# A change to a kernel

A Trainium2 kernel in Tile. Each change is traced through the code before it is run; then its result is given, and at the end why.

## The inputs

From the reference program:

~~~python
D_MODEL = 1024
BATCH = 1
SEQ = 1024
DEPTH = 1
GRID_W = 64
CTX_LEN = 256
N_HEADS = 16
N_KV_HEADS = 4
HEAD_DIM = 64
KV_REP = N_HEADS // N_KV_HEADS
ATTN_W = N_HEADS * HEAD_DIM
KV_W = N_KV_HEADS * HEAD_DIM
Q_BLOCK = 128
ROPE_THETA = 10000.0
ROPE_AXIS_DIM = HEAD_DIM // 2
D_SSM = D_MODEL // 2
SSM_GROUP = 16
N_SSM_GROUPS = D_SSM // SSM_GROUP
SSM_STATE = 64
DT_MIN = 1e-3
DT_MAX = 1e-1
D_FF = 4 * D_MODEL
NORM_EPS = 1e-6
OFF_Q = 0
OFF_K = OFF_Q + ATTN_W
OFF_V = OFF_K + KV_W
OFF_U = OFF_V + KV_W
OFF_GA = OFF_U + D_SSM
OFF_GS = OFF_GA + D_MODEL
W_IN_COLS = OFF_GS + D_MODEL
kernel_name = 'hybrid_s5_gqa_gated_dit_block'
~~~

## The kernel

This version passes the check below. Parts that the changes do not touch are left out, as marked.

~~~python
from contextlib import ExitStack
import numpy as np
import concourse.bass as bass
import concourse.tile as tile
from concourse import mybir
from concourse._compat import with_exitstack
F32 = mybir.dt.float32
F32R = mybir.dt.float32r
I32 = mybir.dt.int32
AF = mybir.ActivationFunctionType
OP = mybir.AluOpType
AX = mybir.AxisListType
PSUM = bass.MemoryType.PSUM
DRAM = bass.MemoryType.DRAM
D = 1024
SEQ = 1024
CTX = 256
NH, NKV, HD = 16, 4, 64
DSSM = 512
NG, PS, GH = 32, 64, 16
DFF = 4096
EPS = 1e-6
GRID_W = 64
def rope_tables():
    half = 16
    inv = (np.float32(10000.0) ** (-np.arange(half, dtype=np.float32) / np.float32(half))).astype(np.float32)
    tok = np.arange(SEQ)
    row = (tok // GRID_W).astype(np.float32)
    col = (tok % GRID_W).astype(np.float32)
    cos = np.zeros((SEQ, 64), np.float32)
    sin = np.zeros((SEQ, 64), np.float32)
    for a, pos in enumerate((row, col)):
        ang = (pos[:, None] * inv).astype(np.float32)
        for h in range(2):
            sl = slice(a * 32 + h * 16, a * 32 + h * 16 + 16)
            cos[:, sl] = np.cos(ang)
            sin[:, sl] = np.sin(ang) * (-1.0 if h == 0 else 1.0)
    t = np.stack([cos, sin]).astype(np.float32).reshape(2, 128, 8, 64)
    return np.ascontiguousarray(t)
@with_exitstack
def block_kernel(ctx, tc, io, out, dbg=None):
    nc = tc.nc
    V, S, G, T = nc.vector, nc.scalar, nc.gpsimd, nc.tensor
    LD = nc.sync
    def pool(name, **kw):
        p = tc.tile_pool(name=name, bufs=1, **kw)
        return p
    def dump(name, ap):
        if dbg is not None:
            dbg(nc, name, ap)
    def rows(ap, r):
        while len(ap.shape) > 1:
            ap = ap[0]
        return ap.rearrange("(k p) -> k p", p=r)
    def bcast_rows(ap, n, parts=128):
        while len(ap.shape) > 1:
            ap = ap[0]
        return bass.AP(tensor=ap.tensor, offset=ap.offset, ap=[[0, parts], [1, n]])
    cst = ctx.enter_context(pool("cst"))
    wp = ctx.enter_context(pool("wp"))
    dr = ctx.enter_context(pool("dr", space=DRAM))
    ident = cst.tile([128, 128], F32, name="ident")
    V.memset(ident, 1.0)
    G.affine_select(ident, ident, pattern=[[1, 128]], compare_op=OP.is_equal, fill=0.0, base=0,
                    channel_multiplier=-1)
    w_in = io["w_in"][0]
    w_mod = io["w_mod"][0]
    R_C, R_B, R_G1, R_G2, R_B1, R_GLU = 0, 16, 64, 72, 80, 112
    NR = 116
    cnt = {"n": 0}
    def wload(src, shape):
        raw = wp.tile([128, 1024], F32, name="wr", tag="wr", bufs=3)
        LD.dma_start(raw[:, :int(np.prod(shape))].rearrange("p (a b) -> p a b", a=shape[0]), src)
        return raw
    def wtile(src, shape, scale_row=None, low=None, raw=None):
        n = int(np.prod(shape))
        if raw is None:
            raw = wload(src, shape)
        H = wp.tile([128, 1024], F32R, name="wH", tag="wH", bufs=4)
        L = wp.tile([128, 1024], F32R, name="wL", tag="wL", bufs=4)
        if scale_row is not None:
            sr = scale_row if shape[0] == 1 else scale_row[:, None, :].to_broadcast([128, shape[0], shape[1]])
            rr = raw[:, :n] if shape[0] == 1 else raw[:, :n].rearrange("p (a b) -> p a b", a=shape[0])
            V.tensor_tensor(rr, rr, sr, op=OP.mult)
        S.activation(H[:, :n], raw[:, :n], AF.Copy)
        (low or G).tensor_tensor(L[:, :n], raw[:, :n], H[:, :n], op=OP.subtract)
        return H, L
    def mm3(ps, pairs):
        n = len(pairs)
        for i, (lH, lL, rH, rL) in enumerate(pairs):
            T.matmul(ps, lH, rH, start=i == 0, stop=False)
            T.matmul(ps, lH, rL, start=False, stop=False)
            T.matmul(ps, lL, rH, start=False, stop=i == n - 1)
    def rsqrt(y, v, tmp):
        V.tensor_scalar(y.bitcast(I32), v.bitcast(I32), -0.5, 1597463007.0, op0=OP.mult, op1=OP.add)
        for _ in range(3):
            V.tensor_tensor(tmp, y, y, op=OP.mult)
            V.scalar_tensor_tensor(tmp, tmp, -0.5, v, op0=OP.mult, op1=OP.mult)
            V.scalar_tensor_tensor(y, tmp, 1.5, y, op0=OP.add, op1=OP.mult)
    hp_ = pool("hp", reuse_waits="tile")
    hpool = hp_.__enter__()
    sq_ = pool("sq", side="right", reuse_waits="tile")
    sq = sq_.__enter__()
    psA_ = pool("psA", space=PSUM, reuse_waits="tile")
    psA = psA_.__enter__()
    def mmb():
        return psA.tile([128, 512], F32, name="mm", tag="mm", bufs=3)
    def six():
        cnt["n"] ^= 1
        return mmb() if cnt["n"] else psA.tile([128, 512], F32, name="s", tag="s", bufs=3)
    def trb():
        return psA.tile([128, 512], F32, name="tr", tag="tr", bufs=2)
    hH = {}
    hL = {}
    def h_tiles(p, f):
        n = 512 if f < 2 else 256
        for k in range(8):
            hH[f, k] = p.tile([128, n], F32R, name=f"hH{f}{k}")
            hL[f, k] = p.tile([128, n], F32R, name=f"hL{f}{k}")
    h_tiles(hpool, 0)
    def h_l(t, k):
        f, i = (t // 4, t % 4) if t < 8 else (2, t - 8)
        return hH[f, k][:, i * 128:(i + 1) * 128], hL[f, k][:, i * 128:(i + 1) * 128]
    def chunk(c0, mid=None):
        ws = []
        for kp in range(4):
            if kp == 3 and mid:
                mid()
            src = w_in[kp * 256:(kp + 1) * 256, c0:c0 + 512].rearrange("(a p) n -> p a n", p=128)
            ws.append(wtile(src, (2, 512)))
        return ws
    def units(ws, ts, n=512, wide=False):
        pss = [(six() if wide else mmb()) for _ in ts]
        per = 8 // len(ws)
        w = 1024 // per
        for k in range(8):
            wH, wL = ws[k // per]
            o = slice((k % per) * w, (k % per) * w + n)
            for ps, t in zip([ps[:, :n] for ps in pss], ts):
                lH, lL = h_l(t, k)
                T.matmul(ps, lH, wH[:, o], start=k == 0, stop=False)
                T.matmul(ps, lL, wH[:, o], start=False, stop=False)
                T.matmul(ps, lH, wL[:, o], start=False, stop=k == 7)
        return pss
    a0_ = pool("a0", reuse_waits="tile")
    ptp = a0_.__enter__()
    pm_ = pool("pm", side="right", reuse_waits="tile")
    pm = pm_.__enter__()
    st_ = pool("st", side="right", reuse_waits="tile")
    st = st_.__enter__()
    rw = pm.tile([128, 128], F32, name="rw")
    x_in = io["x"][0].rearrange("(c t) d -> t c d", t=8)
    c_in = io["ctx"][0].rearrange("(c t) d -> t c d", t=8)
    NC_ = 32
    def pp(name, shape=(128, NC_), dt=F32, p=None):
        return (p or sq).tile(list(shape), dt, name=name)
    xt = {}
    def load_x(t, p, tag, bufs):
        x = p.tile([128, 1024], F32, name=tag, tag=tag, bufs=bufs)
        if t < 8:
            LD.dma_start(x, x_in[t])
        else:
            j = t - 8
            for q in range(4):
                LD.dma_start(x[32 * q:32 * q + 32], c_in[4 * j + q])
        xt[t] = x
    prow = pp("prow", (32, 3, 128), p=pm)
    ldt = pp("ldt", (32, 2), p=pm)
    dprow = pp("dprow", (16, 32), p=pm)
    load_x(0, ptp, "x0", 4)
    LD.dma_start(rw[R_C:R_C + 8], rows(io["c"], 128))
    LD.dma_start(rw[R_C + 8:R_C + 16], rows(io["c_ctx"], 128))
    LD.dma_start(rw[R_B:R_B + 48], rows(io["b_mod"], 128))
    LD.dma_start(rw[R_G1:R_G1 + 8], rows(io["norm1_g"], 128))
    LD.dma_start(rw[R_G2:R_G2 + 8], rows(io["norm2_g"], 128))
    LD.dma_start(rw[R_B1:R_B1 + 32], rows(io["b_mlp1"], 128))
    LD.dma_start(rw[R_GLU:R_GLU + 4], rows(io["b_glu"], 128))
    LD.dma_start(prow[:, 0, :], io["ssm_lambda_re"][0].rearrange("d (q r) p -> (d q) (r p)", r=2))
    LD.dma_start(prow[:, 1, :], io["ssm_lambda_im"][0].rearrange("d (q r) p -> (d q) (r p)", r=2))
    LD.dma_start(ldt, io["ssm_log_dt"][0].rearrange("d (q r) -> (d q) r", r=2))
    LD.dma_start(dprow, rows(io["ssm_d"], 32))
    for t in (1, 2, 3):
        load_x(t, ptp, "x0", 4)
    ssx = cst.tile([128, 10], F32, name="ssx")
    rsx = cst.tile([128, 10], F32, name="rsx")
    tsx = cst.tile([128, 10], F32, name="tsx")
    def tiles_of(f):
        return range(4 * f, 4 * f + 4) if f < 2 else range(8, 10)
    def norm_sq(f):
        for t in tiles_of(f):
            junk = st.tile([128, 1024], F32, name="junk", tag="junk", bufs=1)
            S.activation(junk, xt[t], AF.Square, accum_out=ssx[:, t:t + 1])
    def norm_x(f, sq=True):
        tiles = tiles_of(f)
        a, b = tiles[0], tiles[-1] + 1
        if sq:
            norm_sq(f)
        V.tensor_scalar(ssx[:, a:b], ssx[:, a:b], 1.0 / D, EPS, op0=OP.mult, op1=OP.add)
        rsqrt(rsx[:, a:b], ssx[:, a:b], tsx[:, a:b])
        for t in tiles:
            V.tensor_scalar(xt[t], xt[t], rsx[:, t:t + 1], None, op0=OP.mult)
    norm_sq(0)
    man_ = tc.manual_schedule(engines={mybir.EngineType.PE, mybir.EngineType.DVE})
    man_.__enter__()
    pt = trb()
    T.transpose(pt[:, :NR], rw[:NR], ident[:NR, :NR])
    cols = cst.tile([128, NR], F32, name="cols")
    V.tensor_copy(cols, pt[:, :NR])
    sil = cst.tile([128, 16], F32, name="sil")
    onec = cst.tile([128, 1], F32, name="onec")
    V.memset(onec, 1.0)
    S.activation(sil, pt[:, R_C:R_C + 16], AF.Silu)
    silz = ptp.tile([128, 8, 32], F32, name="silz")
    V.memset(silz, 0.0)
    V.tensor_copy(silz[:, :, 0:2], sil.rearrange("p (w k) -> p k w", w=2))
    def x_tr(f, k):
        p = trb()
        for i, t in enumerate(tiles_of(f)):
            T.transpose(p[:, i * 128:(i + 1) * 128], xt[t][:, k * 128:(k + 1) * 128], ident)
        return p
    def modulate(f, steps=0):
        n = 128 * len(tiles_of(f))
        w = 1 if f == 2 else 0
        for k in range(8):
            p = x_tr(f, k)
            S.activation(hH[f, k], p[:, :n], AF.Identity, bias=shc[:, k, w:w + 1], scale=scc[:, k, w:w + 1])
            hf = st.tile([128, 512], F32, name="hf", tag="hf", bufs=4)
            V.tensor_scalar(hf[:, :n], p[:, :n], scc[:, k, w:w + 1], shc[:, k, w:w + 1], op0=OP.mult, op1=OP.add)
            (V if k % 2 else G).tensor_tensor(hL[f, k], hf[:, :n], hH[f, k], op=OP.subtract)
            later(steps)
    shc = cst.tile([128, 8, 2], F32, name="shc")
    scc = cst.tile([128, 8, 2], F32, name="scc")
    x0T = [ptp.tile([128, 512], F32, name=f"x0T{k}") for k in range(8)]
    m1 = {}
    sel = ptp.tile([128, 4], F32, name="sel")
    iv = ident.rearrange("p (a s m) -> p a s m", a=2, s=2)
    V.tensor_tensor(sel.rearrange("p (s m) -> p s m", s=2), iv[:, 0, :, 0:2], iv[:, 1, :, 0:2], op=OP.add)
    def mod1(q, kk):
        if kk == 0:
            m1[q] = psA.tile([128, 512], F32, name="s", tag="s", bufs=3)
        w = st.tile([128, 1024], F32, name="xt", tag="xt", bufs=4) if kk else \
            wp.tile([128, 1024], F32, name="wr", tag="wr", bufs=3)
        wv = w.rearrange("p (a s n) -> p a s n", a=2, s=2)
        src = w_mod[kk * 256:(kk + 1) * 256, 0:2048].rearrange("(a p) (s n) -> p a s n", p=128, s=2)
        for a in range(2):
            LD.dma_start(wv[:, a], src[:, a, :, q * 256:(q + 1) * 256])
        for a in range(2):
            for sc in range(2):
                j = 32 * (2 * a + sc)
                T.matmul(m1[q][j:j + 32, :256], silz[:, 2 * kk + a, :], wv[:, a, sc, :],
                         start=kk == 0, stop=kk == 3, tile_position=(0, j))
    def mod1_cols(q):
        m1s = ptp.tile([128, 256], F32, name="m1s", tag="m1s", bufs=2)
        S.activation(m1s, m1[q][:, :256], AF.Copy)
        m1t = psA.tile([128, 512], F32, name="s", tag="s", bufs=3)
        for i in range(2):
            T.matmul(m1t[:, i * 4:(i + 1) * 4], m1s[:, i * 128:(i + 1) * 128], sel, start=True, stop=True)
        m1v = m1t[:, :8].rearrange("p (i s m) -> p s i m", i=2, s=2)
        ks = slice(2 * q, 2 * q + 2)
        for sc, dst in enumerate((shc, scc)):
            b0 = R_B + 8 * sc + 2 * q
            V.tensor_tensor(dst[:, ks], m1v[:, sc], cols[:, b0:b0 + 2][:, :, None].to_broadcast([128, 2, 2]),
                            op=OP.add)
        V.scalar_tensor_tensor(scc[:, ks], scc[:, ks], 1.0,
                               cols[:, R_G1 + 2 * q:R_G1 + 2 * q + 2][:, :, None].to_broadcast([128, 2, 2]),
                               op0=OP.add, op1=OP.mult)
        for k in (2 * q, 2 * q + 1):
            S.activation(hH[0, k], x0T[k], AF.Identity, bias=shc[:, k, 0:1], scale=scc[:, k, 0:1])
            V.tensor_scalar(x0T[k], x0T[k], scc[:, k, 0:1], shc[:, k, 0:1], op0=OP.mult, op1=OP.add)
            (G if k % 2 else V).tensor_tensor(hL[0, k], x0T[k], hH[0, k], op=OP.subtract)
    ga_d = dr.tile([8, 128, 1024], F32, name="ga_d")
    gs_d = dr.tile([8, 128, 1024], F32, name="gs_d")
    def gate_load(i):
        c0 = 2048 + 128 * i
        return wtile(w_in[:, c0:c0 + 128].rearrange("(a p) n -> p a n", p=128), (8, 128))
    def gate_half(i, gw, f, o=None):
        wH, wL = gw[i]
        ps = mmb()
        mm3(ps, [(wH[:, k * 128:(k + 1) * 128], wL[:, k * 128:(k + 1) * 128], hH[f, k], hL[f, k]) for k in range(8)])
        o = sp.tile([128, 512], F32, name="go", tag="go", bufs=2) if o is None else o
        S.activation(o, ps, AF.Sigmoid)
        dst = (ga_d if i < 8 else gs_d)[i % 8]
        LD.dma_start(dst[:, f * 512:(f + 1) * 512], o)
    ws_u, acc = [], []
    def w_u(q):
        ws_u.append(wtile(w_in[q * 256:(q + 1) * 256, 1536:2048].rearrange("(a p) n -> p a n", p=128), (2, 512)))
    def u_part(q, t):
        if q == 0:
            acc.append(mmb() if t < 3 else psA.tile([128, 512], F32, name="s", tag="s", bufs=3))
        wH, wL = ws_u[q]
        for k in (2 * q, 2 * q + 1):
            o = slice((k % 2) * 512, (k % 2) * 512 + 512)
            lH, lL = h_l(t, k)
            T.matmul(acc[t], lH, wH[:, o], start=k == 0, stop=False)
            T.matmul(acc[t], lL, wH[:, o], start=False, stop=False)
            T.matmul(acc[t], lH, wL[:, o], start=False, stop=k == 7)
    def x0_tr(k):
        S.activation(x0T[k], x_tr(0, k), AF.Copy)
    class Later:
        def __init__(self, e):
            self.e = e
        def __getattr__(self, nm):
            return lambda *a, **k: put_off.append((getattr(self.e, nm), a, k))
    def later(n):
        for _ in range(min(n, len(put_off))):
            fn, a, k = put_off.pop(0)
            fn(*a, **k)
    put_off = []
    W = Later(V)
    V.tensor_copy(prow[:, 2, :].rearrange("q (r p) -> q r p", r=2), ldt[:, :, None].to_broadcast([32, 2, 64]))
    ptr = trb()
    for i in range(3):
        T.transpose(ptr[:, 32 * i:32 * i + 32], prow[:, i, :], ident[:32, :32])
    T.transpose(ptr[:32, 96:112], dprow, ident[:16, :16])
    lam = pp("lam", (128, 3, NC_), p=pm)
    W.tensor_copy(lam, ptr[:, :96].rearrange("p (a b) -> p a b", a=3))
    dcol = pp("dcol", (32, 16), p=pm)
    W.tensor_copy(dcol, ptr[:32, 96:112])
    lre, lim, ldtc = lam[:, 0, :], lam[:, 1, :], lam[:, 2, :]
    deye = pp("deye", (32, 16, GH))
    e16 = pp("e16", (32, GH), p=pm)
    W.tensor_tensor(e16, ident[:32, 0:16], ident[:32, 16:32], op=OP.add)
    W.tensor_tensor(deye, dcol[:, :, None].to_broadcast([32, 16, GH]), e16[:, None, :].to_broadcast([32, 16, GH]),
                    op=OP.mult)
    MAGIC = 12582912.0
    NA = 11
    tmps = [pp(f"tp{i}", (128, NA, NC_), p=pm) for i in range(4)]
    itmp = pp("itp", (128, 4, NC_), dt=I32, p=pm)
    def vexp(o, x, m):
        xc, n, r, q = [t[:, :m] for t in tmps]
# ... lines 331 to 341 left out
    def vsincos(sn, cs, x):
# ... lines 343 to 354 left out
        W.tensor_tensor(sn, sn, r, op=OP.mult)
        W.tensor_tensor(sn, sn, r, op=OP.add)
        W.tensor_scalar(cs, h2, -1.0 / 3628800.0, None, op0=OP.mult)
        for cf in (1 / 40320.0, -1 / 720.0, 1 / 24.0, -0.5):
            W.scalar_tensor_tensor(cs, cs, cf, h2, op0=OP.add, op1=OP.mult)
        W.tensor_scalar(cs, cs, 1.0, None, op0=OP.add)
        W.tensor_scalar(t, k, 0.25, MAGIC, op0=OP.mult, op1=OP.add)
        W.tensor_scalar(t, t, -MAGIC, None, op0=OP.add)
        W.scalar_tensor_tensor(k, t, -4.0, k, op0=OP.mult, op1=OP.add)
        W.scalar_tensor_tensor(t, k, -1.0, k, op0=OP.mult, op1=OP.max)
        W.tensor_scalar(r, t, -1.0, 1.0, op0=OP.mult, op1=OP.add)
        W.tensor_scalar(t, t, -1.0, 2.0, op0=OP.mult, op1=OP.add)
        W.tensor_tensor(k, k, t, op=OP.mult)
        W.tensor_tensor(h2, cs, k, op=OP.mult)
        W.tensor_tensor(t, sn, k, op=OP.mult)
        W.tensor_tensor(cs, cs, r, op=OP.mult)
        W.tensor_tensor(sn, sn, r, op=OP.mult)
        W.tensor_tensor(cs, cs, t, op=OP.subtract)
        W.tensor_tensor(sn, sn, h2, op=OP.add)
    dt = pp("dt", (128, 1, NC_), p=pm)
    zr = pp("zr", (128, 4, NC_), p=pm)
    zi = pp("zi", (128, NA, NC_), p=pm)
    er = pp("er", (128, 4, NC_), p=pm)
    PRe = pp("PRe", (128, 9, NC_), p=pm)
    PIm = pp("PIm", (128, 9, NC_), p=pm)
    WIm = pp("WIm", (128, NA, NC_))
    WRe = pp("WRe", (128, NA, NC_))
    r8 = pp("r8")
    vexp(dt, ldtc[:, None, :], 1)
    W.tensor_tensor(zr[:, 0], lre, dt[:, 0], op=OP.mult)
    W.tensor_tensor(zi[:, 0], lim, dt[:, 0], op=OP.mult)
    W.tensor_scalar(zr[:, 1:2], zr[:, 0:1], 2.0, None, op0=OP.mult)
    W.tensor_scalar(zr[:, 2:4], zr[:, 0:2], 4.0, None, op0=OP.mult)
    for m, n in ((1, 1), (2, 2), (4, 4), (8, 3)):
        W.tensor_scalar(zi[:, m:m + n], zi[:, 0:n], float(2 ** m), None, op0=OP.mult)
    vexp(er, zr, 4)
    vsincos(WIm, WRe, zi)
    W.memset(PRe[:, 0, :], 1.0)
    W.memset(PIm[:, 0, :], 0.0)
    for i in range(4):
        W.tensor_tensor(PRe[:, 1 << i], er[:, i], WRe[:, i], op=OP.mult)
        W.tensor_tensor(PIm[:, 1 << i], er[:, i], WIm[:, i], op=OP.mult)
    W.tensor_copy(r8, er[:, 3])
    def cmul(E1, E2, oR, oI, aR, aI, bR, bI, t1, t2, t3=None, t4=None):
        t3 = t1 if t3 is None else t3
        t4 = t2 if t4 is None else t4
        E1.tensor_tensor(t1, aR, bR, op=OP.mult)
        E1.tensor_tensor(t2, aI, bI, op=OP.mult)
        E2.tensor_tensor(oR, t1, t2, op=OP.subtract)
        E1.tensor_tensor(t3, aR, bI, op=OP.mult)
        E1.tensor_tensor(t4, aI, bR, op=OP.mult)
        E2.tensor_tensor(oI, t3, t4, op=OP.add)
    for m, n in ((2, 1), (4, 3)):
        br = PRe[:, m:m + 1, :].to_broadcast([128, n, NC_])
        bi = PIm[:, m:m + 1, :].to_broadcast([128, n, NC_])
        cmul(W, W, PRe[:, m + 1:m + n + 1, :], PIm[:, m + 1:m + n + 1, :], PRe[:, 1:n + 1, :], PIm[:, 1:n + 1, :],
             br, bi, tmps[0][:, :n], tmps[1][:, :n])
    later(40)
    norm_x(0, False)
    for kk in range(4):
        mod1(0, kk)
        if kk == 2:
            w_u(0)
    x0_tr(0)
    x0_tr(1)
    u_sb = sq.tile([128, NG, 8, GH], F32, name="u_sb")
    ucT = sq.tile([128, NG, 32], F32, name="ucT")
    mod1_cols(0)
    later(5)
    todo = [(q, kk) for q in range(1, 4) for kk in range(4)]
    def ahead(n):
        for _ in range(min(n, len(todo))):
            q, kk = todo.pop(0)
            mod1(q, kk)
            if kk == 3:
                w_u(q)
    for k in range(2, 8):
        x0_tr(k)
        if k in (3, 5, 6, 7):
            ahead(1)
    for q in range(4):
        for t in range(4):
            u_part(q, t)
            ahead(1)
            later((4, 4, 4, 0)[q])
            if q < 3 and t == 1:
                mod1_cols(q + 1)
    for t in range(4):
        S.activation(u_sb[:, :, t, :], acc[t].rearrange("p (g h) -> p g h", h=GH), AF.Copy)
    for t in (4, 5, 6, 7):
        load_x(t, st, "xt", 4)
    graw = wload(w_in[:, 2048:2176].rearrange("(a p) n -> p a n", p=128), (8, 128))
    gH = ptp.tile([128, 1024], F32R, name="gH")
    gL = ptp.tile([128, 1024], F32R, name="gL")
    S.activation(gH, graw, AF.Copy)
    G.tensor_tensor(gL, graw, gH, op=OP.subtract)
    gate_half(0, {0: (gH, gL)}, 0, st.tile([128, 512], F32, name="hf", tag="hf", bufs=4))
    a0_.__exit__(None, None, None)
    hp1_ = pool("hp1", reuse_waits="tile")
    h_tiles(hp1_.__enter__(), 1)
    hc_ = pool("hc", reuse_waits="tile")
    h_tiles(hc_.__enter__(), 2)
    norm_x(1)
    modulate(1, 4)
    later(len(put_off))
    man_.__exit__(None, None, None)
    for t in (8, 9):
        load_x(t, st, "xt", 4)
    def u_units(ts):
        for ps, t in zip(units(ws_u, ts), ts):
            if t < 8:
                S.activation(u_sb[:, :, t, :], ps.rearrange("p (g h) -> p g h", h=GH), AF.Copy)
            else:
                for q in range(4):
                    S.activation(uc_sb[:, :, 4 * (t - 8) + q, :],
                                 ps[32 * q:32 * q + 32].rearrange("p (g h) -> p g h", h=GH), AF.Copy)
    u_units([4, 5])
    B_in = {}
    for nm in ("re", "im"):
        b = st.tile([128, 512], F32, name="hf", tag="hf", bufs=4).rearrange("p (n h) -> p n h", h=GH)
        src = io["ssm_b_" + nm][0].rearrange("d (q r) p h -> (r p) (d q) h", r=2)
        LD.dma_start(b, src)
        B_in[nm] = b
    PWR = pp("PWR", (128, 2, 10, 16))
    PWI = pp("PWI", (128, 2, 10, 16))
    for pw, src in ((PWR, PRe), (PWI, PIm)):
        V.memset(pw, 0.0)
        G.tensor_copy(pw[:, 0, 0:9, :], src[:, ::-1, 0:16])
        G.tensor_copy(pw[:, 1, 1:10, :], src[:, :, 16:32])
    den, fr, fi, nr = pp("den", p=pm), pp("fr", p=pm), pp("fi", p=pm), pp("nr", p=pm)
    t0 = tmps[0][:, 0]
    V.tensor_tensor(den, lre, lre, op=OP.mult)
    V.tensor_tensor(t0, lim, lim, op=OP.mult)
    V.tensor_tensor(den, den, t0, op=OP.add)
    V.reciprocal(den, den)
    V.tensor_scalar(nr, PRe[:, 1, :], -1.0, None, op0=OP.add)
    ni = PIm[:, 1, :]
    V.tensor_tensor(fr, nr, lre, op=OP.mult)
    V.tensor_tensor(t0, ni, lim, op=OP.mult)
    V.tensor_tensor(fr, fr, t0, op=OP.add)
    V.tensor_tensor(fr, fr, den, op=OP.mult)
    V.tensor_tensor(fi, ni, lre, op=OP.mult)
    V.tensor_tensor(t0, nr, lim, op=OP.mult)
    V.tensor_tensor(fi, fi, t0, op=OP.subtract)
    V.tensor_tensor(fi, fi, den, op=OP.mult)
    BbR = pp("BbR", (128, NC_, GH))
    BbI = pp("BbI", (128, NC_, GH))
    bt1, bt2 = [st.tile([128, 512], F32, name="hf", tag="hf", bufs=4).rearrange("p (n h) -> p n h", h=GH)
                for _ in range(2)]
    sh3 = [128, NC_, GH]
    cmul(V, V, BbR, BbI, B_in["re"], B_in["im"], fr[:, :, None].to_broadcast(sh3), fi[:, :, None].to_broadcast(sh3),
         bt1, bt2)
    dump("PRe", PRe)
    dump("PIm", PIm)
    dump("BbR", BbR)
    dump("BbI", BbI)
    dump("WRe", WRe)
    CT, craws = {}, {}
    for nm in ("re", "im"):
        craw = pm.tile([128, 2, 2, 128], F32, name="craw" + nm)
        src = io["ssm_c_" + nm][0].rearrange("d (o q r) h p -> d o q h r p", o=2, r=2)
# ... lines 516 to 522 left out
    for nm in ("re", "im"):
        p = trb()
        for d in range(2):
            for o in range(2):
                T.transpose(p[:, (2 * d + o) * 128:(2 * d + o) * 128 + 128], craws[nm][:, d, o, :], ident)
        V.tensor_scalar(CT[nm], p.rearrange("p (q h) -> p q h", h=GH), 1.0 if nm == "re" else -1.0, None, op0=OP.mult)
    u_units([6, 7])
    modulate(2)
    st_.__exit__(None, None, None)
    pm_.__exit__(None, None, None)
    sp1_ = pool("sp1", reuse_waits="tile")
    sp1 = sp1_.__enter__()
    NCH = 160
    def col(d, q):
        return d * 16 + q
    Et = {}
    def phasors(q2):
        ER = sp1.tile([128, 2, 2, NCH], F32, name="ER", tag="ER", bufs=2)
        EI = sp1.tile([128, 2, 2, NCH], F32, name="EI", tag="EI", bufs=2)
# ... lines 542 to 544 left out
        for k in range(8):
# ... lines 546 to 550 left out
            t1 = sp1.tile([128, 2, 2, 64], F32, name="et1", tag="et1", bufs=1)
            t2 = sp1.tile([128, 2, 2, 64], F32, name="et2", tag="et2", bufs=1)
            cmul(V, V, ER[:, :, :, m:m + n], EI[:, :, :, m:m + n], ER[:, :, :, 0:n], EI[:, :, :, 0:n], wv[0], wv[1],
                 t1[:, :, :, :n], t2[:, :, :, :n])
    def both(tab, q, n):
        return tab.rearrange("p (d q) h -> p d q h", d=2)[:, :, q:q + 1, :].to_broadcast([128, 2, n, GH])
    def pws(tab, q, i0, n):
        return tab[:, :, i0:i0 + n, q:q + 1].to_broadcast([128, 2, n, GH])
    def pair_params(q):
        X = sp1.tile([128, 2, 2, 8, GH], F32, name="X", tag="X", bufs=1)
        t1 = sp1.tile([128, 2, 8, GH], F32, name="xt1", tag="xt1", bufs=1)
        t2 = sp1.tile([128, 2, 8, GH], F32, name="xt2", tag="xt2", bufs=1)
        cmul(V, V, X[:, 0], X[:, 1], both(BbR, q, 8), both(BbI, q, 8), pws(PWR, q, 1, 8), pws(PWI, q, 1, 8), t1, t2)
        CA = sp1.tile([128, 2, 2, 10, GH], F32, name="CA", tag="CA", bufs=2)
        cr, ci, pr, pi = both(CT["re"], q, 10), both(CT["im"], q, 10), pws(PWR, q, 0, 10), pws(PWI, q, 0, 10)
        t1 = sp1.tile([128, 2, 10, GH], F32, name="ct1", tag="ct1", bufs=1)
        t2 = sp1.tile([128, 2, 10, GH], F32, name="ct2", tag="ct2", bufs=1)
# ... lines 568 to 570 left out
        t1 = sp1.tile([128, 2, 10, GH], F32, name="ct1", tag="ct1", bufs=1)
        t2 = sp1.tile([128, 2, 10, GH], F32, name="ct2", tag="ct2", bufs=1)
# ... lines 573 to 575 left out
        BB = sp1.tile([128, 2, 2, 32], F32, name="BB", tag="BB", bufs=1)
# ... lines 577 to 586 left out
    uc_sb = uc.tile([32, NG, 8, GH], F32, name="uc_sb")
# ... lines 588 to 590 left out
    for g8 in range(0, NG, 16):
        p = trb()
        for i in range(16):
            T.transpose(p[:, i * 32:(i + 1) * 32], uc_sb[:, g8 + i].rearrange("p s h -> p (s h)"),
                        ident[:32, :32])
        V.tensor_copy(ucT[:, g8:g8 + 16, :], p.rearrange("p (g c) -> p g c", c=32))
    uc_.__exit__(None, None, None)
# ... lines 598 to 604 left out
    strip_d = dr.tile([16, 32, 240], F32, name="strip_d")
    def pair_strips(q, X, CA, BB):
        XT = sp.tile([128, 2, 2, 128], F32, name="XT", tag="XT", bufs=1)
        pX = trb()
        for d in range(2):
            for r in range(2):
                T.transpose(pX[:, (2 * d + r) * 128:(2 * d + r + 1) * 128], X[:, r, d].rearrange("p s h -> p (s h)"),
                            ident)
        S.activation(XT.rearrange("p d r c -> p (d r c)"), pX, AF.Copy)
        pS = psA.tile([128, 512], F32, name="s", tag="s", bufs=3)
        for r in range(2):
            T.matmul(pS[:32, 0:128], BB[:, 0, r, :], CA[:, r, 0, 1:9, :], start=r == 0, stop=False)
        for r in range(2):
            T.matmul(pS[:32, 112:128], BB[:, 1, r, :], CA[:, r, 1, 1, :], start=False, stop=False)
        T.matmul(pS[:32, 112:128], ident[:32, :32], deye[:, q, :], start=False, stop=True)
        for r in range(2):
            T.matmul(pS[:32, 128:240], BB[:, 1, r, :], CA[:, r, 1, 2:9, :], start=r == 0, stop=r == 1)
        stp = sp.tile([32, 240], F32, name="stp", tag="stp", bufs=1)
        S.activation(stp, pS[:32, 0:240], AF.Copy)
        LD.dma_start(strip_d[q], stp)
        M0 = sp.tile([128, 2, 128], F32, name="M0", tag="M0", bufs=2)
# ... lines 626 to 630 left out
    def pair_u(q):
        Ug = sp.tile([128, 2, 192], F32, name="Ug", tag="Ug", bufs=2)
        pU = trb()
        for r in range(2):
            T.transpose(pU[:, r * 128:(r + 1) * 128], u_sb[:, 2 * q + r].rearrange("p s h -> p (s h)"), ident)
        S.activation(Ug[:, :, 32:160], pU[:, :256].rearrange("p (r c) -> p r c", r=2), AF.Copy)
        V.tensor_copy(Ug[:, :, 0:32], ucT[:, 2 * q:2 * q + 2, :])
        V.tensor_copy(Ug[:, :, 160:192], ucT[:, 2 * q:2 * q + 2, :])
        return Ug
    def pair_states(q, XT, Ug):
        pr = psA.tile([128, 512], F32, name="s", tag="s", bufs=3)
        pi = psA.tile([128, 512], F32, name="s", tag="s", bufs=3)
# ... lines 643 to 648 left out
        ER, EI = Et[q // 2]
# ... lines 650 to 652 left out
        def rt(name, n=NCH, bufs=1):
            return sp.tile([128, 2, n], F32, name=name, tag=name, bufs=bufs)
        t1, t2, t3, t4 = rt("q1"), rt("q2"), rt("q3"), rt("q4")
        V.tensor_tensor(t1, sr, er_, op=OP.mult)
        V.tensor_tensor(t2, si, ei_, op=OP.mult)
        G.tensor_tensor(t1, t1, t2, op=OP.add)
        V.tensor_tensor(t3, si, er_, op=OP.mult)
        V.tensor_tensor(t4, sr, ei_, op=OP.mult)
# ... lines 661 to 666 left out
        H = sp.tile([128, 2, 2, 128], F32, name="H", tag="H", bufs=2)
# ... lines 668 to 679 left out
    def pair_out(q, CA, M0, Ug, H):
        for r in range(2):
            py = trb() if r else psA.tile([128, 512], F32, name="s", tag="s", bufs=3)
            o = py[:, :128]
            ks = slice(64 * r, 64 * r + 64)
            T.matmul(o, Ug[:, r, 32:160], M0[:, r, :], start=True, stop=False)
            for d in range(2):
                off = 0 if d == 0 else 2
                for c in range(2):
                    hh = H[ks, c, d, :]
                    T.matmul(o, hh, CA[ks, c, d, off:off + 8, :], start=False, stop=(d == 1 and c == 1))
            S.activation(u_sb[:, 2 * q + r].rearrange("p s h -> p (s h)"), o, AF.Copy)
# ... lines 692 to 694 left out
    for q in range(16):
# ... lines 696 to 702 left out
        H = pair_states(q, XT, Ug)
# ... lines 704 to 716 left out
    y2_d = dr.tile([4, 128, 1024], F32, name="y2_d")
# ... lines 718 to 724 left out
    for t in range(8):
        y_ = yp.tile([128, 512], F32, name=f"yld{t}")
        S.activation(y_.rearrange("p (g h) -> p g h", h=GH), u_sb[:, :, 7 - t, :], AF.Gelu_apprx_tanh)
        yld.append(y_)
    for f in range(2):
        yf, gH, gL = [], [], []
        for c in range(4):
            p = trb()
            for t in range(4):
                T.transpose(p[:, t * 128:(t + 1) * 128], yld[4 * f + t][:, c * 128:(c + 1) * 128], ident)
            a = yp.tile([128, 512], F32, name="yf", tag="yf", bufs=4)
            h = yp.tile([128, 512], F32R, name="ygH", tag="ygH", bufs=4)
            l = yp.tile([128, 512], F32R, name="ygL", tag="ygL", bufs=4)
# ... lines 738 to 743 left out
        for c in range(4):
# ... lines 745 to 751 left out
            sg = yp.tile([128, 512], F32, name="sg", tag="sg", bufs=2)
            S.activation(sg, ps, AF.Sigmoid, bias=cols[:, R_GLU + c:R_GLU + c + 1])
            V.tensor_tensor(sg, sg, yf[c], op=OP.mult)
            LD.dma_start(y2_d[c][:, f * 512:(f + 1) * 512], sg)
# ... lines 756 to 759 left out
    NK = 10
    KH, K2 = [None] * 4, [None] * 4
    for h in range(4):
        if h == 3:
            Vt = kvp.tile([128, NK, 256], F32, name="Vt")
        KH[h] = kvp.tile([128, NK * 128], F32R, name=f"KH{h}")
        K2[h] = kvp.tile([65, NK * 128], F32R, name=f"K2{h}")
    def rope_tab(g, src):
        LD.dma_start(g, bcast_rows(io[src], 64))
        cs_ = rp.tile([128, 8, 64], F32, name="cos")
        sn_ = rp.tile([128, 8, 64], F32, name="sin")
# ... lines 771 to 781 left out
    gk = rp.tile([128, 64], F32, name="gk")
    tab = rope_tab(gk, "k_norm_g")
    def norm_rope(us, nh):
        n = nh * 64
        m = nh * len(us)
        vv = rp.tile([128, 16], F32, name="vv", tag="vv", bufs=2)[:, :m]
        yy = rp.tile([128, 16], F32, name="yy", tag="yy", bufs=2)[:, :m]
        tt = rp.tile([128, 16], F32, name="tt", tag="tt", bufs=2)[:, :m]
        for i, (ps, t, o) in enumerate(us):
            sq = rp.tile([128, 512], F32, name="sq", tag="sq", bufs=1)
# ... lines 792 to 797 left out
        for i, (ps, t, o) in enumerate(us):
            qn = rp.tile([128, 512], F32, name="qn", tag="qn", bufs=2)
# ... lines 800 to 807 left out
            t1 = rp.tile([128, 512], F32, name="t1", tag="t1", bufs=1)
# ... lines 809 to 817 left out
    def k_prep(tiles):
        c0 = tiles[0] * 128
        n = 128 * len(tiles)
        for pr_ in range(2):
            p = trb()
            for i, t in enumerate(tiles):
                T.transpose(p[:, i * 128:(i + 1) * 128], ksb[t][:, pr_ * 128:(pr_ + 1) * 128], ident)
            w = slice(c0, c0 + n)
            ha, hb = 2 * pr_, 2 * pr_ + 1
# ... lines 827 to 832 left out
    for ts in ([0, 1], [2], [3], [8], [9], [4, 5], [6, 7]):
        late = ts[0] in (4, 6)
        us = []
        for ps, t in zip(units(ws, ts, 256 if late else 512, True), ts):
            if late:
                ksb[t] = Vt[:, t, :]
            else:
                S.activation(Vt[:, t, :], ps[:, 256:512], AF.Copy)
                ksb[t] = rp.tile([128, 256], F32, name="ksb", tag="ksb", bufs=6)
# ... lines 842 to 849 left out
    for h in range(4):
        S.activation(K2[h][64:65, :], ident[0:1, 0:1].to_broadcast([1, NK * 128]), AF.Copy, scale=-1.0)
    qe_ = pool("qe", side="right", reuse_waits="tile")
    qe = qe_.__enter__()
    rp_ = pool("rq", reuse_waits="tile")
    rp = rp_.__enter__()
    gq = rp.tile([128, 64], F32, name="gq")
    tab = rope_tab(gq, "q_norm_g")
    q_d = dr.tile([8, 128, 1024], F32, name="q_d")
    steps = [(p, f) for p in range(8) for f in range(2)]
    NS = len(steps)
    QQ = {}
    def msb():
        return trb()
    def mxb():
        return psA.tile([128, 512], F32, name="s", tag="s", bufs=3)
    def qprep(s):
        p_, f = steps[s]
        ql = qe.tile([128, 4, 128], F32, name="ql", tag="ql", bufs=2)
        LD.dma_start(ql, q_d[4 * f:4 * f + 4, :, p_ * 128:(p_ + 1) * 128].rearrange("t p c -> p t c"))
        Q1 = qe.tile([128, 2, 512], F32R, name="Q1", tag="Q1", bufs=3)
        Q2 = qe.tile([65, 2, 512], F32R, name="Q2", tag="Q2", bufs=3)
        QQ[s] = (Q1, Q2, qe.tile([128, 8, 3], F32, name="m3", tag="m3", bufs=2))
        yield
        tr = msb()
        for i in range(4):
            T.transpose(tr[:, i * 128:(i + 1) * 128], ql[:, i, :], ident)
        S.activation(Q1[0:64, 0], tr[0:64], AF.Copy)
        S.activation(Q1[64:128, 1], tr[64:128], AF.Copy)
# ... lines 879 to 883 left out
    def maxima(s):
# ... lines 885 to 902 left out
        def fin():
            mm_ = qe.tile([128, 8], F32, name="mm_", tag="mm_", bufs=2)
            V.tensor_reduce(mm_, m3, axis=AX.X, op=OP.max)
            tr = msb()
            T.transpose(tr[:8, :128], mm_, ident)
            mr = qe.tile([8, 128], F32R, name="mr", tag="mr", bufs=2)
            S.activation(mr, tr[:8, :128], AF.Copy)
            LD.dma_start(Q2[64:65].bitcast(F32).rearrange("o j (t c) -> o (j t) c", c=128), mr.bitcast(F32))
        return [mx(t, c) for t in range(4) for c in range(3) if c < 2 or t % 2 == 0], fin
    ROWS = True
    ms = []
    for n in range(2):
        ws = chunk(512 * n)
        for ts in ([0, 1], [2], [3], [4], [5], [6, 7]) if n == 0 else ([0, 1], [2], [3], [4], [5], [6], [7]):
            us = [(ps, t, rp.tile([128, 512], F32, name="qo", tag="qo", bufs=2)) for ps, t in zip(units(ws, ts, wide=n == 0), ts)]
# ... lines 918 to 956 left out
    ones = ap.tile([128, 64], F32, name="ones")
    V.memset(ones, 1.0)
    Ps = [ap.tile([128, 1024], F32, name=f"P{i}") for i in range(6)]
    rl_ = al.tile([128, 512], F32, name="rl")
    lrow_ = al.tile([128, 512], F32, name="lrow")
    pv2 = [al.tile([128, 512], F32, name=f"pvs{i}") for i in range(2)]
    lc2 = [al.tile([128, 8], F32, name=f"lcol{i}") for i in range(2)]
    aD = al.tile([128, 1024], F32, name="aD")
    def mxb():
        return psB.tile([128, 512], F32, name="mx", tag="mx", bufs=3)
    msb = mxb
    l_d = dr.tile([NS, 2, 512], F32, name="l_d")
    PP = {}
    ST = {}
    def scores(s, kt, mid=None):
# ... lines 972 to 974 left out
        sT = psB.tile([128, 1024], F32, name="sT", tag="sT", bufs=2)
# ... lines 976 to 983 left out
        P = Ps[(s * NK + kt) % 6]
        S.activation(P, sT, AF.Exp, scale=HD ** -0.5)
        PP[s, kt] = P
    def values(s, kt):
        kv = steps[s][0] // 2
        if kt == 0:
            pv = psB.tile([128, 512], F32, name="pv", tag="pv", bufs=1)
            accP = ap.tile([128, 1024], F32, name="accP", tag="accP", bufs=2)
            accD = ap.tile([128, 1024], F32, name="accD", tag="accD", bufs=1) if s % 2 == 0 else aD
            ST[s] = (pv, accP, accD)
        pv, accP, accD = ST[s]
        P = PP[s, kt]
# ... lines 996 to 1004 left out
    def take(s):
        pv, accP, accD = ST[s]
        pvs = pv2[s % 2]
        S.activation(pvs, pv, AF.Copy)
        ST[s] = (pvs, accP, accD)
    def add_rows(s, i):
        accP, accD = ST[s][-2:]
        V.tensor_tensor(accD, PP[s, 8] if i == 0 else accD, PP[s, 9] if i == 0 else accP, op=OP.add)
    def sums(s, lp=None):
        pvs, _, accD = ST[s]
        lp = msb() if lp is None else lp
        for j in range(2):
            T.matmul(lp[64 * j:64 * j + 64, :], ones, accD[:, j * 512:(j + 1) * 512], start=True, stop=True)
        lrow = lrow_
        S.activation(lrow, lp, AF.Copy)
        lcol = lc2[s % 2]
        for j in range(2):
            LD.dma_start(lcol[64 * j:64 * j + 64], lrow[64 * j:64 * j + 1, :])
        ST[s] = (pvs, lcol)
    def inverse(s):
        pvs, lcol = ST[s]
        V.reciprocal(lcol, lcol)
        LD.dma_start(l_d[s].rearrange("j (p e) -> (j p) e", e=8), lcol)
        rl = rl_
        for j in range(2):
            LD.dma_start(rl[64 * j:64 * j + 64], bcast_rows(l_d[s][j], 512, 64))
        ST[s] = (pvs, rl)
    def finish(s, E=G):
        p_, f = steps[s]
        pvs, rl = ST[s]
        a_ = ao.tile([128, 512], F32, name=f"at{p_}{f}")
        at[p_, f] = a_
        E.tensor_tensor(a_, pvs, rl, op=OP.mult)
        dump(f"at{p_}{f}", a_)
    m2_d = dr.tile([4, 1, 1024], F32, name="m2_d")
    m2 = {}
    def mod2(i, acc=None, row=None, ps=None):
        sec, k = i // 10, i % 10
        if acc is None:
            if k == 0:
                m2["acc"] = wp.tile([128, 1024], F32, name="wL", tag="wL", bufs=4)
            acc = m2["acc"]
        c = slice((sec + 2) * 1024, (sec + 3) * 1024)
        if k < 8:
            w = wp.tile([128, 1024], F32, name="wr", tag="wr", bufs=3)
            LD.dma_start(w, w_mod[k * 128:(k + 1) * 128, c])
            if k == 0:
                V.tensor_scalar(acc, w, sil[:, k:k + 1], None, op0=OP.mult)
            else:
                V.scalar_tensor_tensor(acc, w, sil[:, k:k + 1], acc, op0=OP.mult, op1=OP.add)
        else:
            h = slice((k - 8) * 512, (k - 7) * 512)
            if k == 8:
                w = wp.tile([128, 1024], F32, name="wr", tag="wr", bufs=3)
# ... lines 1059 to 1066 left out
    def wbr_raw(d):
        return wtile(io["w_br_ssm"][0][:, d * 128:(d + 1) * 128].rearrange("(a p) n -> p a n", p=128), (4, 128))
    def early(i):
# ... lines 1070 to 1072 left out
        elif i < 2:
            tg = ("wH", "wL")[i]
            for cc in range(2):
                y = wp.tile([128, 1024], F32, name=tg, tag=tg, bufs=4)
# ... lines 1077 to 1081 left out
    MK = (4,)
    m2_todo = list(range(10))
    ORDER = {mybir.EngineType.PE, mybir.EngineType.DVE, mybir.EngineType.Activation, mybir.EngineType.Pool}
# ... lines 1085 to 1116 left out
    def split(hi, lo, x, E):
        S.activation(hi, x, AF.Copy)
        E.tensor_tensor(lo, x, hi, op=OP.subtract)
# ... lines 1120 to 1130 left out
    def mmc():
        return psC.tile([128, 512], F32, name="mm", tag="mm", bufs=6)
    def trc():
        return psC.tile([128, 512], F32, name="tr", tag="tr", bufs=2)
    mdp = ctx.enter_context(pool("mdp", side="right", reuse_waits="tile"))
    g2row = mdp.tile([128, 1024], F32, name="g2row")
    sh2 = mdp.tile([128, 8], F32, name="sh2")
    sc2 = mdp.tile([128, 8], F32, name="sc2")
    g1p_ = pool("g1p", side="right", reuse_waits="tile")
    g1row = g1p_.__enter__().tile([128, 1024], F32, name="g1row")
# ... lines 1141 to 1143 left out
    def y2_split(f):
        for c in range(4):
            if (c, f) == (2, 0):
                add_rows(NS - 1, 1)
            yH[c, f] = y2p.tile([128, 512], F32R, name=f"y2H{c}{f}")
            yL[c, f] = y2p.tile([128, 512], F32R, name=f"y2L{c}{f}")
            split(yH[c, f], yL[c, f], yraw[c // 2, f][:, (c % 2) * 512:(c % 2) * 512 + 512], G if c == 3 else V)
    pbs = {}
    def merge_b(d, f):
        if f == 0 and d not in wb_pre:
            wb_pre[d] = wbr_raw(d)
        wb = wb_pre[d] if f == 0 else wb_pre.pop(d)
        pbs[d, f] = mmc()
        mm3(pbs[d, f], [(wb[0][:, k * 128:(k + 1) * 128], wb[1][:, k * 128:(k + 1) * 128], yH[k, f], yL[k, f])
                        for k in range(4)])
    def wat(d):
        c = slice(d * 128, (d + 1) * 128)
        return wtile(io["w_br_attn"][0][:, c].rearrange("(a p) n -> p a n", p=128), (8, 128))
# ... lines 1162 to 1164 left out
    def gate_b(d, f):
        gs = gsp.tile([128, 512], F32, name="gs", tag="gs", bufs=6) if d < 7 else m2acc[:, f * 512:(f + 1) * 512]
        LD.dma_start(gs, gs_d[d][:, f * 512:(f + 1) * 512])
        V.tensor_tensor(gs, pbs.pop((d, f)), gs, op=OP.mult)
        ss[d, f] = gs
# ... lines 1170 to 1183 left out
    def at_split(f):
        for p_ in range(8):
            aH[p_, f] = ah.tile([128, 512], F32R, name=f"aH{p_}{f}")
            aL[p_, f] = ah.tile([128, 512], F32R, name=f"aL{p_}{f}")
            split(aH[p_, f], aL[p_, f], at[p_, f], G if p_ % 3 == 1 and p_ < 7 else V)
# ... lines 1189 to 1202 left out
    mrg = {(d, f): mg.tile([128, 512], F32, name=f"mr{d}{f}") for d in range(8) for f in range(2)}
    m2acc = mg.tile([128, 1024], F32, name="m2acc")
    m2row = mg.tile([128, 512], F32, name="m2row")
    gas = [mg.tile([128, 512], F32, name=f"ga{i}") for i in range(4)]
    mL, mH = {}, {}
    last = []
    def gate_a(d, f, pa, ga):
        V.tensor_tensor(ga, pa, ga, op=OP.mult)
        (V if d == 7 else G).tensor_tensor(mrg[d, f], ga, ss[d, f], op=OP.add)
# ... lines 1212 to 1224 left out
    def w_out_tile(n, kp):
        src = io["w_out"][0][kp * 256:(kp + 1) * 256, n * 512:(n + 1) * 512].rearrange("(a p) n -> p a n", p=128)
        return wtile(src, (2, 512), scale_row=g1row[:, n * 512:(n + 1) * 512])
# ... lines 1228 to 1241 left out
    LD.dma_start(sc2, m2_d[2].rearrange("o (k p) -> (o p) k", p=128))
    V.scalar_tensor_tensor(sc2, sc2, 1.0, cols[:, R_G2:R_G2 + 8], op0=OP.add, op1=OP.mult)
    for f in range(2):
        merge_b(7, f)
# ... lines 1246 to 1255 left out
    mHL = {(d, f): [mh.tile([128, 512], F32R, name=f"m{i}{d}{f}") for i in "HL"]
# ... lines 1257 to 1268 left out
    x2 = [x2p.tile([128, 1024], F32, name=f"x2{t}") for t in range(8)]
    gb2 = x2p.tile([128, 1024], F32, name="gb2")
    LD.dma_start(gb2, bcast_rows(io["b_mlp2"], 1024))
    h2H, h2L = {}, {}
    def h2_tiles(p, f):
        for k in range(8):
            h2H[k, f] = p.tile([128, 512], F32R, name=f"h2H{k}{f}")
            h2L[k, f] = p.tile([128, 512], F32R, name=f"h2L{k}{f}")
    h2_tiles(ctx.enter_context(pool("h2a", reuse_waits="tile")), 0)
    n2 = ctx.enter_context(pool("n2", reuse_waits="tile"))
    xs4 = [n2.tile([128, 1024], F32, name=f"xs{i}") for i in range(4)]
    ss2 = n2.tile([128, 8], F32, name="ss2")
    rs2 = n2.tile([128, 8], F32, name="rs2")
    ts2 = n2.tile([128, 8], F32, name="ts2")
# ... lines 1283 to 1285 left out
    def norm2(f):
        a, b = 4 * f, 4 * f + 4
        for t in range(a, b):
            xs[t] = xs4[t % 4]
            S.activation(xs[t], x2[t], AF.Square, accum_out=ss2[:, t:t + 1])
        V.tensor_scalar(ss2[:, a:b], ss2[:, a:b], 1.0 / D, EPS, op0=OP.mult, op1=OP.add)
        rsqrt(rs2[:, a:b], ss2[:, a:b], ts2[:, a:b])
        for t in range(a, b):
            V.tensor_scalar(xs[t], x2[t], rs2[:, t:t + 1], None, op0=OP.mult)
            dump(f"x2{t}", x2[t])
    def mod_h2(f, ks):
        for k in ks:
            p = trc()
            for i in range(4):
                T.transpose(p[:, i * 128:(i + 1) * 128], xs[4 * f + i][:, k * 128:(k + 1) * 128], ident)
            S.activation(h2H[k, f], p, AF.Identity, bias=sh2[:, k:k + 1], scale=sc2[:, k:k + 1])
            hf = n2.tile([128, 512], F32, name="hf", tag="hf", bufs=2)
            V.tensor_scalar(hf, p, sc2[:, k:k + 1], sh2[:, k:k + 1], op0=OP.mult, op1=OP.add)
            (V if k % 2 else G).tensor_tensor(h2L[k, f], hf, h2H[k, f], op=OP.subtract)
# ... lines 1305 to 1339 left out
    NB = 16
    sqs = {}
    def mlp1_tile(ft):
        w = wtile(w1[:, ft * 128:(ft + 1) * 128].rearrange("(a p) n -> p a n", p=128), (8, 128))
        sqs[ft] = [ml.tile([128, 1024], F32R, name=nm, tag=nm, bufs=4) for nm in ("sH", "sL")]
        return w
    def mlp1_half(ft, w, f):
        wH, wL = w
        sH, sL = sqs[ft]
        ps = mmc()
        mm3(ps, [(wH[:, k * 128:(k + 1) * 128], wL[:, k * 128:(k + 1) * 128], h2H[k, f], h2L[k, f])
                 for k in range(8)])
        r = ml.tile([128, 512], F32, name="r", tag="r", bufs=2)
        S.activation(r, ps, AF.Relu, bias=cols[:, R_B1 + ft:R_B1 + ft + 1])
        o = slice(f * 512, (f + 1) * 512)
        S.activation(sH[:, o], r, AF.Square)
        V.tensor_tensor(r, r, r, op=OP.mult)
        G.tensor_tensor(sL[:, o], r, sH[:, o], op=OP.subtract)
    def mlp1(b):
        for ft in (2 * b, 2 * b + 1):
            w = mlp1_tile(ft)
            for f in range(2):
                mlp1_half(ft, w, f)
    def mlp1_first():
        w = {}
        for ft in range(4):
            w[ft] = mlp1_tile(ft)
            mlp1_half(ft, w[ft], 0)
            if ft in (1, 2):
                mod_h2(1, range(4 * ft - 4, 4 * ft))
        for ft in range(4):
            mlp1_half(ft, w[ft], 1)
# ... lines 1372 to 1395 left out
_INS = ["x", "c", "ctx", "c_ctx", "w_mod", "b_mod", "norm1_g", "norm2_g", "w_in", "q_norm_g", "k_norm_g",
        "ssm_lambda_re", "ssm_lambda_im", "ssm_log_dt", "ssm_b_re", "ssm_b_im", "ssm_c_re", "ssm_c_im",
        "ssm_d", "w_glu", "b_glu", "w_br_attn", "w_br_ssm", "w_out", "w_mlp1", "b_mlp1", "w_mlp2", "b_mlp2"]
def build(shapes, dbg=None):
    import concourse.bacc as _bacc
    nc = _bacc.Bacc("TRN2", target_bir_lowering=False, num_devices=1)
    io = {n: nc.dram_tensor(f"in_{n}_dram", shapes[n], F32, kind="ExternalInput").ap() for n in _INS}
    io["rope"] = nc.dram_tensor("in_rope_dram", (2, 128, 8, 64), F32, kind="ExternalInput").ap()
    out = nc.dram_tensor("out_0_dram", (1, SEQ, D), F32, kind="ExternalOutput").ap()
    with tile.TileContext(nc) as tc:
        block_kernel(tc, io, out, dbg)
    return nc
def kernel(**inputs):
    from concourse.bass_utils import run_bass_kernel_spmd as _run
    arrays = {f"in_{n}_dram": np.ascontiguousarray(inputs[n]) for n in _INS}
    nc = build({n: arrays[f"in_{n}_dram"].shape for n in _INS})
    arrays["in_rope_dram"] = rope_tables()
    r = _run(nc, [arrays], core_ids=[0])
    return r.results[0]["out_0_dram"]
~~~

## The check

Each version is built for the chip and then run in the instruction-level simulator with its race detector on. The run must end, and the outputs must be finite and agree with the reference within bounds. A version can fail by a data race, a semaphore race, a deadlock, NaN or inf, wrong values, a read of memory that it has not written, or a refusal by the build. The simulator fills memory that was never written with NaN and refuses most reads of bytes that still belong to an earlier tile. Tile gives a tile its slot at its first write; tiles of one tag take their slots in the order in which the code first writes them, while other ready work may be reordered; a deadlock over slots is found when the kernel is built. The race detector takes semaphore waits and drains, with what follows from them, as order. Queue order serves between TensorE's matmuls and transposes, except in the row-tile case below; on another engine it does not order a compute instruction's write after an earlier compute instruction's read, whatever the distance. It also counts as data races, when nothing orders them, two engines on one PSUM bank and 32-partition quadrant, reads included; two matmuls from different row tiles of one tiling mode into one bank and quadrant; and two Pool instructions in which different Q7 cores both read or both write the same 16 partitions, the cores being counted from each operand's start partition. A wait on an engine's compute instruction covers its earlier compute instructions. Most reads of SBUF or PSUM bytes last written under another tensor's name are refused, padding included.

## Change 1, to the kernel above

~~~diff
--- before.py
+++ after.py
@@ -65,8 +65,8 @@
                     channel_multiplier=-1)
     w_in = io["w_in"][0]
     w_mod = io["w_mod"][0]
-    R_C, R_B, R_G1, R_G2, R_B1, R_GLU = 0, 16, 64, 72, 80, 112
-    NR = 116
+    R_B, R_G1, R_G2, R_B1, R_GLU = 0, 48, 56, 64, 96
+    NR = 100
     cnt = {"n": 0}
     def wload(src, shape):
         raw = wp.tile([128, 1024], F32, name="wr", tag="wr", bufs=3)
@@ -149,6 +149,7 @@
     st_ = pool("st", side="right", reuse_waits="tile")
     st = st_.__enter__()
     rw = pm.tile([128, 128], F32, name="rw")
+    rc = pm.tile([16, 128], F32, name="rc")
     x_in = io["x"][0].rearrange("(c t) d -> t c d", t=8)
     c_in = io["ctx"][0].rearrange("(c t) d -> t c d", t=8)
     NC_ = 32
@@ -168,19 +169,17 @@
     ldt = pp("ldt", (32, 2), p=pm)
     dprow = pp("dprow", (16, 32), p=pm)
     load_x(0, ptp, "x0", 4)
-    LD.dma_start(rw[R_C:R_C + 8], rows(io["c"], 128))
-    LD.dma_start(rw[R_C + 8:R_C + 16], rows(io["c_ctx"], 128))
+    LD.dma_start(rc[0:8], rows(io["c"], 128))
+    LD.dma_start(rc[8:16], rows(io["c_ctx"], 128))
+    load_x(1, ptp, "x0", 4)
+    LD.dma_start(prow[:, 0, :], io["ssm_lambda_re"][0].rearrange("d (q r) p -> (d q) (r p)", r=2))
+    LD.dma_start(prow[:, 1, :], io["ssm_lambda_im"][0].rearrange("d (q r) p -> (d q) (r p)", r=2))
+    load_x(2, ptp, "x0", 4)
+    LD.dma_start(ldt, io["ssm_log_dt"][0].rearrange("d (q r) -> (d q) r", r=2))
+    LD.dma_start(dprow, rows(io["ssm_d"], 32))
+    load_x(3, ptp, "x0", 4)
     LD.dma_start(rw[R_B:R_B + 48], rows(io["b_mod"], 128))
     LD.dma_start(rw[R_G1:R_G1 + 8], rows(io["norm1_g"], 128))
-    LD.dma_start(rw[R_G2:R_G2 + 8], rows(io["norm2_g"], 128))
-    LD.dma_start(rw[R_B1:R_B1 + 32], rows(io["b_mlp1"], 128))
-    LD.dma_start(rw[R_GLU:R_GLU + 4], rows(io["b_glu"], 128))
-    LD.dma_start(prow[:, 0, :], io["ssm_lambda_re"][0].rearrange("d (q r) p -> (d q) (r p)", r=2))
-    LD.dma_start(prow[:, 1, :], io["ssm_lambda_im"][0].rearrange("d (q r) p -> (d q) (r p)", r=2))
-    LD.dma_start(ldt, io["ssm_log_dt"][0].rearrange("d (q r) -> (d q) r", r=2))
-    LD.dma_start(dprow, rows(io["ssm_d"], 32))
-    for t in (1, 2, 3):
-        load_x(t, ptp, "x0", 4)
     ssx = cst.tile([128, 10], F32, name="ssx")
     rsx = cst.tile([128, 10], F32, name="rsx")
     tsx = cst.tile([128, 10], F32, name="tsx")
@@ -203,13 +202,12 @@
     man_ = tc.manual_schedule(engines={mybir.EngineType.PE, mybir.EngineType.DVE})
     man_.__enter__()
     pt = trb()
-    T.transpose(pt[:, :NR], rw[:NR], ident[:NR, :NR])
+    T.transpose(pt[:, :16], rc, ident[:16, :16])
     cols = cst.tile([128, NR], F32, name="cols")
-    V.tensor_copy(cols, pt[:, :NR])
     sil = cst.tile([128, 16], F32, name="sil")
     onec = cst.tile([128, 1], F32, name="onec")
     V.memset(onec, 1.0)
-    S.activation(sil, pt[:, R_C:R_C + 16], AF.Silu)
+    S.activation(sil, pt[:, :16], AF.Silu)
     silz = ptp.tile([128, 8, 32], F32, name="silz")
     V.memset(silz, 0.0)
     V.tensor_copy(silz[:, :, 0:2], sil.rearrange("p (w k) -> p k w", w=2))
@@ -409,18 +407,24 @@
         bi = PIm[:, m:m + 1, :].to_broadcast([128, n, NC_])
         cmul(W, W, PRe[:, m + 1:m + n + 1, :], PIm[:, m + 1:m + n + 1, :], PRe[:, 1:n + 1, :], PIm[:, 1:n + 1, :],
              br, bi, tmps[0][:, :n], tmps[1][:, :n])
-    later(40)
+    later(8)
     norm_x(0, False)
     for kk in range(4):
         mod1(0, kk)
         if kk == 2:
             w_u(0)
+    LD.dma_start(rw[R_G2:R_G2 + 8], rows(io["norm2_g"], 128))
+    LD.dma_start(rw[R_B1:R_B1 + 32], rows(io["b_mlp1"], 128))
+    LD.dma_start(rw[R_GLU:R_GLU + 4], rows(io["b_glu"], 128))
     x0_tr(0)
     x0_tr(1)
+    pt = trb()
+    T.transpose(pt[:, :NR], rw[:NR], ident[:NR, :NR])
+    V.tensor_copy(cols, pt[:, :NR])
     u_sb = sq.tile([128, NG, 8, GH], F32, name="u_sb")
     ucT = sq.tile([128, NG, 32], F32, name="ucT")
     mod1_cols(0)
-    later(5)
+    later(0)
     todo = [(q, kk) for q in range(1, 4) for kk in range(4)]
     def ahead(n):
         for _ in range(min(n, len(todo))):
@@ -455,7 +459,7 @@
     hc_ = pool("hc", reuse_waits="tile")
     h_tiles(hc_.__enter__(), 2)
     norm_x(1)
-    modulate(1, 4)
+    modulate(1, 0)
     later(len(put_off))
     man_.__exit__(None, None, None)
     for t in (8, 9):
~~~

### Trace

**Step 1. The hunks in order.**
- Row constants: `R_C` goes; `R_B, R_G1, R_G2, R_B1, R_GLU = 0, 48, 56, 64, 96`, `NR = 100`.
- New tile `rc` [16,128] F32 in `pm`, 512 bytes per partition.
- Load order on SP: `c` and `c_ctx` go to `rc`; `prow`, `ldt` and `dprow` mix with x loads; `R_G2`, `R_B1` and `R_GLU` rows leave this place.
- The first `pt` (tag `tr`) holds the transpose of `rc` only; the `cols` copy leaves; `sil` reads `pt[:, :16]`.
- `later(40)` becomes `later(8)`; three `rw` DMAs come after the `mod1(0, kk)` loop; a second `pt = trb()`, a transpose of `rw[:NR]` and the `cols` copy come after `x0_tr(1)`; `later(5)` becomes `later(0)`.
- `modulate(1, 4)` becomes `modulate(1, 0)`.

**Step 2. Do the rows still tile `rw`?** `b_mod` has 6*1024 = 6144 values, 48 rows: 0..47. `norm1_g` gives 8 rows: 48..55. `norm2_g`: 56..63. `b_mlp1` has 4096 values, 32 rows: 64..95. `b_glu` has 512, 4 rows: 96..99. The transpose reads `rw[:100]`, so each row is written once and no NaN row enters. All five DMAs precede `T.transpose(pt[:, :NR], rw[:NR], ident[:NR, :NR])` in the code, so Tile's dependency on `rw` orders them. The output is [128,100], 400 bytes of a 2 KiB bank.

**Step 3. `rc`.** `rc[0:8]` and `rc[8:16]` fill all 16 rows. Stationary/moving shapes: data [16,128], identity [16,16], output [128,16]. Columns 0..7 are `c` and 8..15 are `c_ctx`, the order that `sil.rearrange("p (w k) -> p k w", w=2)` expects. The only reader of this first `pt` is now `S.activation(sil, pt[:, :16], AF.Silu)`, over columns the transpose wrote. Growth is 512 bytes in `pm`, while `cols` shrinks by 64; a total cannot be formed with lines left out.

**Step 4. Is `cols` read before its new write?** Printed readers: `mod1_cols` (R_B, R_G1), the GLU sigmoid (R_GLU), `sc2` (R_G2), `mlp1_half` (R_B1). The first call is `mod1_cols(0)`, which follows `V.tensor_copy(cols, pt[:, :NR])`. Between the old and new places stand `norm_x(0, False)`, `mod1(0, kk)`, `w_u(0)`, `x0_tr(0)` and `x0_tr(1)`; none touches `cols`. In `mod1_cols(3)`, `b0 = 0 + 8 + 6 = 14`, columns 14..15, the scale rows of `b_mod`; R_G1 + 6 = 54..55. Both hold what the names say. All printed users go through the names. Whether a left-out line, in `mod2` for instance, names `R_C` or a literal column is not visible.

**Step 5. Slots of tag `tr`, two buffers.** First writes in order: pt, ptr, x_tr(0,0), x_tr(0,1), second pt, x_tr(0,2). PE and DVE follow code order under `manual_schedule`.
- x_tr(0,0) can take pt's slot: released after Silu on ACT, which needs only the first transpose.
- x_tr(0,1) can take the slot of ptr or that of x_tr(0,0), whichever is free. The readers of ptr are deferred: `W.tensor_copy(lam, ptr[...])` and `W.tensor_copy(dcol, ptr[:32, 96:112])`. Could `later(8)` leave them in `put_off`? They are entries 0 and 1, so the eight emitted entries include both, before `x0_tr`. Closed by `later(8)` itself.
- The second pt can take the slot that `S.activation(x0T[0], ...)` frees; x_tr(0,2) can take the one that the copy of `x0T[1]` frees. Both are ACT work with no later dependency.
- x_tr(0,3) can take the second pt's slot after the DVE `cols` copy, which stands before `mod1_cols(0)` in DVE order.

**Step 6. Can the SP queue hold the late `rw` rows back in a cycle?** The second transpose waits for DMAs coded after the w_mod loads. `mod1(0,0)` takes `wr` slot 0, `w_u(0)` `wr` slot 1, and kk = 1, 2, 3 take three of the four `xt` slots. None waits for a slot to be released. The three `rw` DMAs themselves have no data waits, since `rw` has had no reader. Loads that do need released slots, such as `mod1(1,2)` (slot of `mod1(0,1)`) come later in code, and the `rw` rows are ready earlier. PE before the second transpose needs `rc`, `prow`, `dprow`, `ident`, `mod1(0, *)` data, `silz` and x; DVE before it needs norm and `lam` inputs. No edge runs back from the `cols` copy to any of these.

**Step 7. Load mix.** x tiles 0..3 each take one of four `x0` slots in order. `prow[:, 0]`, `prow[:, 1]`, `ldt` and `dprow` still land before `V.tensor_copy(prow[:, 2, :]...)` and the `ptr` transposes in code order. Moving their positions changes timing only.

**Step 8. The deferred DVE chain.** `put_off` keeps append order and `later` pops from the front, so values such as the reuse of `tmps` run in the same sequence. Emission now: 8, then per (q, t) 4 for q = 0, 1, 2, that is 48, 0 for q = 3, `modulate(1, 0)` none, and finally `later(len(put_off))` the remainder. So nothing is dropped. Does any code before that last call read a result? Candidates are `deye`, `PRe`, `PIm`, `WRe`, `WIm`, `r8`. `deye` is read in `pair_strips`; `PRe` first in the `PWR` copies after `u_units([4, 5])`; `lre` and `lim` in the `den` lines. All follow the final call.

**Step 9. Do the late entries outlive their tiles?** `a0_.__exit__` comes before the final `later`. The printed W operands are in `pm` (`lam`, `dcol`, `e16`, `tmps`, `dt`, `zr`, `zi`, `er`, `PRe`, `PIm`), in `sq` (`WRe`, `WIm`, `r8`, `deye`), `ident` in `cst`, or `ptr` in `psA`. None is in `ptp`. `pm_` exits after `modulate(2)`. `ptr` has been read already (step 5), so no stale PSUM bytes are read. The bodies of `vexp` and `vsincos` are partly left out; their printed operands are the same `pm` and `sq` tiles.

**Step 10. Bank sharing and races.** The second pt's bank is written by PE, read by DVE, then overwritten by a later `tr` tile. The PSUM page of the Trainium skill says two engines at once on one bank and quadrant raise an error; Tile tracks each tile's accessors and the slot reuse, and no second live tile shares that bank. Removing the DVE read from the first pt removes an ACT/DVE pair there. The transposes here all read operands that start at partition 0, so they share one row tile; `tile_position` appears only in `mod1`, on `s` banks.

**Step 11. Neighbours.** In DVE order, the `cols` copy [128,100] is PSUM to SBUF with one input, legal for its engine. `mod1_cols(0)` follows and reads `cols` on the same engine. The VectorE page says the DRAIN after an op does not secure a same-engine read after write; Tile emits that wait because `cols` is a tracked tile. `later(0)` executes `range(0)`, harmless.

**Step 12. Weighing.** No fault has been met. The riskiest new access is the delayed `cols` copy feeding `mod1_cols(0)`, closed by its place before that call with all 100 rows of `rw` loaded. The second risk, the `ptr` slot under the shorter `later(8)`, is closed by the two ptr reads being first in `put_off`. The forecast is that the version passes, with residual doubt over left-out uses of the removed name and over space.

Verdict before the run: it passes the check (chance of passing: 91 in 100).

### Result

The version passed the check.

## Why change 1 passed

A near version produced NaN or inf:

~~~text
NonfiniteError: tr_277 has 2048 nan elements, 13.793103448275861%
~~~

From that version to this one:

~~~diff
--- before.py
+++ after.py
@@ -66,6 +66,6 @@
     w_in = io["w_in"][0]
     w_mod = io["w_mod"][0]
-    R_C, R_B, R_G1, R_G2, R_B1, R_GLU = 0, 16, 64, 72, 80, 112
-    NR = 116
+    R_B, R_G1, R_G2, R_B1, R_GLU = 0, 48, 56, 64, 96
+    NR = 100
     cnt = {"n": 0}
     def wload(src, shape):
@@ -408,5 +408,5 @@
         cmul(W, W, PRe[:, m + 1:m + n + 1, :], PIm[:, m + 1:m + n + 1, :], PRe[:, 1:n + 1, :], PIm[:, 1:n + 1, :],
              br, bi, tmps[0][:, :n], tmps[1][:, :n])
-    later(30)
+    later(8)
     norm_x(0, False)
     for kk in range(4):
@@ -425,5 +425,5 @@
     ucT = sq.tile([128, NG, 32], F32, name="ucT")
     mod1_cols(0)
-    later(5)
+    later(0)
     todo = [(q, kk) for q in range(1, 4) for kk in range(4)]
     def ahead(n):
~~~

The place that could most easily break is the moved transpose `T.transpose(pt[:, :NR], rw[:NR], ident[:NR, :NR])`. The `c` and `c_ctx` rows now load into `rc`, so `rw` is renumbered with no gap. `R_B, R_G1, R_G2, R_B1, R_GLU = 0, 48, 56, 64, 96` with 48, 8, 8, 32 and 4 rows fills 0..99, and `NR = 100` reads just those. All five row loads stand before the transpose in the code, and Tile orders them by their accesses to `rw`.

The near version shows what those constants prevent. It kept `R_C, R_B, R_G1, R_G2, R_B1, R_GLU = 0, 16, 64, 72, 80, 112` and `NR = 116`, while nothing loaded rows 0..15. By the check's own rule, unwritten memory is NaN. Sixteen rows become 16 columns over 128 partitions: 2048 elements, and 2048 of 128 * 116 = 14848 is 13.793%, the count and share printed for `tr_277`. The message does not name the source tile, but the match pins it. The two changed `later` counts do not explain the message.

The `ptr` slot also holds: `later(8)` emits the `lam` and `dcol` copies, the first two deferred entries, before `x0_tr(1)` needs a slot.

On a chip. No chip run of this version is shown, and a pass in the simulator leaves that open.

The trace in hindsight. The forecast was right. Step 2 decided it: it counted rows 0..99 against `NR = 100`, exactly the property the near version broke. Step 5 also checked the slot of `ptr` under `later(8)`. Recounted: 4 * 4 * 3 = 48 deferred entries in the `u_part` loop, `b0` = 14 for `mod1_cols(3)`, and 512 bytes for `rc` against 64 saved in `cols`. The pass settles the doubts about space and about hidden uses of `R_C`. Steps 4 and 9 rested partly on left-out lines, `mod2`, `vexp` and `vsincos`, and said so.

To carry over. When rows move out of a tile that is later transposed as a whole, recount its row offsets and the transpose's extent against the loads that remain: any row still inside the extent with no writer enters as unwritten memory.
